# A change to a kernel

A Trainium2 kernel in raw Bass. Each change is traced through the code before it is run; then its result is given, and at the end why.

## The inputs

From the reference program:

~~~python
D_MODEL = 1024
BATCH = 1
SEQ = 1024
DEPTH = 1
DEC_BATCH = 8
DEC_SEQ = 4
PAST_LEN = 4096
PAGE_SIZE = 128
N_Q_HEADS = 8
N_KV_HEADS = 2
Q_PER_KV = N_Q_HEADS // N_KV_HEADS
HEAD_DIM = 64
ATTN_WIDTH = N_Q_HEADS * HEAD_DIM
KV_WIDTH = N_KV_HEADS * HEAD_DIM
CMP_BLOCK = 32
CMP_STRIDE = 16
CMP_RATIO = CMP_BLOCK // CMP_STRIDE
SLC_BLOCK = 64
N_SELECT = 16
WINDOW = 512
WIN_Q_BLOCK = 128
SLC_Q_BLOCK = 64
SSM_WIDTH = D_MODEL // 2
SSM_GROUP = 16
N_SSM_GROUPS = SSM_WIDTH // SSM_GROUP
SSM_STATE = 64
DT_MIN = 1e-3
DT_MAX = 1e-1
N_BUCKETS = 32
MAX_DISTANCE = 128
D_FF = 4 * D_MODEL
IN_SPLITS = (ATTN_WIDTH,) + (KV_WIDTH,) * 6 + (3 * N_Q_HEADS, SSM_WIDTH, D_MODEL, D_MODEL)
IN_WIDTH = sum(IN_SPLITS)
RMS_EPS = 1e-6
NEG_INF = -1e30
TINY = 1e-30
kernel_name = 'nsa_s5_parallel_hybrid_step'
~~~

The reference program's inputs, by name, type and shape:

~~~text
x_prompt: float32 [1, 1024, 1024]
x_sample: float32 [8, 4, 1024]
cache_k_cmp: float32 [1, 320, 128, 2, 64]
cache_v_cmp: float32 [1, 320, 128, 2, 64]
cache_k_slc: float32 [1, 320, 128, 2, 64]
cache_v_slc: float32 [1, 320, 128, 2, 64]
cache_k_win: float32 [1, 8, 512, 2, 64]
cache_v_win: float32 [1, 8, 512, 2, 64]
state_ssm_re: float32 [1, 8, 32, 64]
state_ssm_im: float32 [1, 8, 32, 64]
page_table: int32 [8, 32]
c_prompt: float32 [1, 1024]
c_sample: float32 [8, 1024]
rel_bias: float32 [32, 8]
w_ada: float32 [1, 1024, 6144]
b_ada: float32 [1, 6144]
g_norm_mix: float32 [1, 1024]
g_norm_mlp: float32 [1, 1024]
w_in: float32 [1, 1024, 3864]
cmp_pe: float32 [1, 2, 32, 64]
cmp_w1: float32 [1, 2, 32, 64, 64]
cmp_b1: float32 [1, 2, 64]
cmp_w2: float32 [1, 2, 64, 64]
ssm_lambda_re: float32 [1, 32, 64]
ssm_lambda_im: float32 [1, 32, 64]
ssm_log_dt: float32 [1, 32]
ssm_b_re: float32 [1, 32, 64, 16]
ssm_b_im: float32 [1, 32, 64, 16]
ssm_c_re: float32 [1, 32, 16, 64]
ssm_c_im: float32 [1, 32, 16, 64]
ssm_d: float32 [1, 512]
w_glu: float32 [1, 512, 512]
w_br_attn: float32 [1, 512, 1024]
w_br_ssm: float32 [1, 512, 1024]
w_out: float32 [1, 1024, 1024]
w_ff1: float32 [1, 1024, 4096]
w_ff2: float32 [1, 4096, 1024]
g_final: float32 [1024]
~~~

## The kernel

This version passes the check below. Parts that the changes do not touch are left out, as marked.

~~~python
from contextlib import ExitStack
import numpy as np
import concourse.bass as bass
from concourse import mybir
ALU = mybir.AluOpType
ACT = mybir.ActivationFunctionType
F32 = mybir.dt.float32
F32R = mybir.dt.float32r
I32 = mybir.dt.int32
U32 = mybir.dt.uint32
AXX = mybir.AxisListType.X
P = 128
D = 1024
KD = D // P
T = 1024
TB = T // P
NSEQ, TS = 8, 4
NS = NSEQ * TS
NT = T + NS
SL = NT // 3
HQ, G, R, HD = 8, 2, 4, 64
KVW = G * HD
# ... lines 23 to 25 left out
CHK = 16
WIN = 512
F = 4 * D
SSM = D // 2
SG, SI, SP = 32, 16, 64
# ... lines 31 to 37 left out
KV0 = HQ * HD
GN0 = KV0 + 6 * KVW
# ... lines 40 to 46 left out
def load_wait(eng, sem, n):
    eng.wait_ge(sem, 16 * n)
# ... lines 49 to 53 left out
    def sem(name):
        taken.append(nc.alloc_semaphore(name=f"{name}_{stage}"))
        return taken[-1]
# ... lines 57 to 63 left out
        mm = pe.matmul(out[g:g + 32, :], scT[:, k, :], w[:, k, :], start=(k < 4), stop=(k >= 4), skip_group_check=True)
# ... lines 65 to 67 left out
def stage_inputs(nc, e):
    NBLK = ADA_EARLY // 4
    with ExitStack() as c:
        sb = lambda n, s, d=F32: c.enter_context(nc.sbuf_tensor(n, s, d))
        sem = stage_semaphores(nc, c, "in")
# ... lines 73 to 101 left out
        def _(sp):
            for tb in range(TB + 1):
                n = tokens(tb)
                src = e.x_prompt[0, tb * P:(tb + 1) * P, :] if tb < TB else e.x_sample.rearrange("n t d -> (n t) d")
# ... lines 106 to 114 left out
        def _(act):
# ... lines 116 to 137 left out
            for tb in range(TB + 1):
                act.wait_ge(h_turned, 2 * tb + 1)
                out, src = turned_to(e.hT, tb, 0)
# ... lines 141 to 203 left out
        def _(dve):
# ... lines 205 to 220 left out
            for i in range(NBLK):
                if i:
                    for tb in range(3 * (i - 1), 3 * i):
                        dve.wait_ge(h_turned, 2 * tb + 2)
                        dve.tensor_copy(*turned_to(e.hT, tb, 1)).then_inc(h_kept[1], 1)
# ... lines 226 to 239 left out
            for k in range(KD // 2, KD):
                dve.tensor_scalar(e.hT[:, k, 0:T], e.hT[:, k, 0:T], amp[:, k, 0:1], e.mod[:, k, 0:1], ALU.mult, ALU.add).then_inc(modulated, 1)
# ... lines 242 to 249 left out
def stage_ssm(nc, e):
# ... lines 251 to 253 left out
    with ExitStack() as c:
        sb = lambda n, s, d=F32: c.enter_context(nc.sbuf_tensor(n, s, d))
        sem = stage_semaphores(nc, c, "ssm")
# ... lines 257 to 303 left out
        finrow = sb("finrow", [P, 4, P])
        x0row = finrow[:, 0:2, :]
# ... lines 306 to 317 stand in the diff
        NU = LC + TS
        NG3 = -(-SG // 3)
        U_FIRST = -(-SG // 6)
        G_ORDER = (0, 1, 4, 5, 2, 3, 6, 7)
        bank = e.bank
        @block.sync
        def _(sp):
# ... lines 325 to 330 left out
                sp.dma_start(x0row[:, i, :], s[0].rearrange("n (j g) p -> (n j) (g p)", g=2)).then_inc(S["x0_loaded"], 16)
            sp.dma_start(dT[:, :], e.ssm_d[0].rearrange("(g i) -> i g", i=SI), allow_slow_non_contiguous=True).then_inc(S["d_loaded"], 16)
# ... lines 333 to 338 stand in the diff
                sp.dma_start(Tm[SI * k:SI * (k + 1), :, k:LC, :], hall[:, :, 0:LC - k, :]).then_inc(S["toeplitz_loaded"], 16)
            sp.wait_ge(S["u_products"], LC + 1)
# ... lines 341 to 346 left out
            sp.dma_start(e.h_keep, e.hT[:, :, :]).then_inc(S["h_stored"], 16)
            load_wait(sp, e.states_stored, 4)
            load_wait(sp, S["h_stored"], 1)
            load_wait(sp, S["windows_moved"], 2)
        @block.gpsimd
        def _(pool):
# ... lines 353 to 365 left out
            while m < NCH:
                nj = NJ if 2 * m < NCH else H8
                if 2 * m == NCH:
                    pool.sem_inc(S["last_power"], 1)
# ... lines 370 to 387 left out
            pool.sem_inc(S["rotations_ready"], 1)
            pool.wait_ge(S["sample_inputs_done"], 1)
            pool.memset(Tm[:, :, :, :], 0.0).then_inc(S["toeplitz_cleared"], 1)
        @block.tensor
        def _(pe):
# ... lines 393 to 454 left out
            pe.wait_ge(S["g_ready"], 1)
# ... lines 456 to 467 left out
            for b in range(4):
                if b >= 2:
                    pe.wait_ge(S["lags_kept"], 2 * b - 2)
                for q in range(0, 8, 2):
                    j = 4 * b + q // 2
                    for part, (B, Fx) in enumerate(((BBre, Fre), (BBim, Fim))):
                        for h in range(2):
                            o = bank[4 + 2 * (b % 2) + h][0:SI, q // 2 * P:(q // 2 + 1) * P]
                            mm = pe.matmul(o, B[64 * h:64 * h + SP, j, :], Fx[64 * h:64 * h + SP, j, 0:LC, :].rearrange("p l o -> p (l o)"),
# ... lines 477 to 483 stand in the diff
                for j in range(NJ):
                    for h in range(2):
                        o = ci * P + j * NSEQ
# ... lines 487 to 494 stand in the diff
            for i in range(2):
                mm = pe.transpose(bank[0][:, (2 + i) * P:(3 + i) * P], xs[:, i, :, :].rearrange("p n j -> p (n j)"), ident[:, :])
# ... lines 497 to 502 stand in the diff
                for q in range(0, 8, 2):
# ... lines 504 to 556 left out
        def _(act):
# ... lines 558 to 600 left out
            for x in range(8):
                b, h = x // 2, x % 2
# ... lines 603 to 608 stand in the diff
                act.activation(Y[:, :, 8 * b + h:8 * b + 8:2, :], bank[4 + 2 * (b % 2) + h][:, :].rearrange("p (g k o) -> p k g o", g=4, k=LC),
                               ACT.Gelu_apprx_tanh).then_inc(S["y_gelu_done"], 1)
            act.wait_ge(S["y_done"], 8 + 2)
            for x in range(8):
                i, h = x // 2, x % 2
                act.activation(Ys[:, :, 2 * i + h:SG:8, :], bank[h][32 * i:32 * i + NSEQ, 0:256].rearrange("p (g k o) -> p k g o", g=4, k=TS),
# ... lines 615 to 624 left out
            for i in range(12):
                f, s = i // 3, i % 3
                act.wait_ge(S["gate_products"], i + 1)
                act.activation(e.ossmT[:, f, s * SL:(s + 1) * SL], bank[i % 4][:, 0:SL], ACT.Sigmoid).then_inc(S["gate_sigmoids"], 1)
        @block.vector
        def _(dve):
# ... lines 631 to 655 left out
            dve.sem_inc(S["angles_ready"], 1)
# ... lines 657 to 685 left out
            for i in range(2):
                src = bank[3 + i][:, :].rearrange("p (j g o) -> p j g o", g=2, o=SI)
# ... lines 688 to 704 left out
            dve.sem_inc(S["g_ready"], 1)
# ... lines 706 to 715 left out
            dve.sem_inc(S["tables_ready"], 1)
# ... lines 717 to 719 left out
            dve.wait_ge(S["last_power"], 1)
# ... lines 721 to 733 left out
            for half in range(2):
                j0 = half * H8
                jj = slice(j0, j0 + H8)
                dve.wait_ge(S["g_turned"], 4 * half + 4)
# ... lines 738 to 741 left out
                dve.wait_ge(S["inputs_done"], half + 1)
                for q in range(2):
# ... lines 744 to 748 left out
                    a, b = t0[:, 0:4, 1:E1], t1[:, 0:4, 1:E1]
                    link(tt(sr, br, rr, ALU.mult))
# ... lines 751 to 756 stand in the diff
                    dve.wait_ge(S["lags_kept"], 8)
                    tt(hall[:, :, 0, :], hall[:, :, 0, :], dI[:, :, :], ALU.add).then_inc(S["lags_ready"], 1)
# ... lines 759 to 768 left out
                tt(si, si, t0[:, :, :], ALU.add).then_inc(S["states_scanned"], 1)
                dve.wait_ge(S["states_scanned"], half + 1)
            dve.wait_ge(S["sample_inputs_done"], 1)
# ... lines 772 to 782 left out
            dve.wait_ge(S["last_states_turned"], 1)
            dve.tensor_copy(finrow[0:NJ, 0:2, :], bank[0][0:NJ, 0:2 * P].rearrange("p (c m) -> p c m", c=2)).then_inc(S["prompt_rows_kept"], 1)
            dve.wait_ge(S["prompt_rows_kept"], 1)
# ... lines 786 to 789 left out
def table_steps(nc, e, sb, sem):
    tab = sb("tab", [NB + 1, HQ])
    oh = sb("oh", [NB + 1, 2 * BW])
    line = sb("line", [HQ, BW])
    perow = sb("perow", [16, 2, P])
    peT = sb("peT", [P, 2, 16])
    b1row = sb("b1row", [1, 2, HD])
    ptab = sb("ptab", [P, NSEQ * 2], I32)
    pf = sb("pf", [P, NSEQ * 2])
    bias_table_loaded, masked_row_set, onehot_loaded, bias_products, line_kept, lines_stored, bias_tiles_loaded, cleared, near_bias_kept, cmp_weights_loaded, cmp_rows_loaded, pe_turned, cmp_bias_kept, cmp_bias_products, pages_loaded, row_index_step, queries_laid = (sem(n) for n in (
        "bias_table_loaded", "masked_row_set", "onehot_loaded", "bias_products", "line_kept", "lines_stored", "bias_tiles_loaded", "cleared", "near_bias_kept", "cmp_weights_loaded", "cmp_rows_loaded", "pe_turned", "cmp_bias_kept", "cmp_bias_products",
        "pages_loaded", "row_index_step", "queries_laid"))
    rb = nc.dram_tensor("bias_lines", (P, HQ, BW), F32, kind="Internal").ap()
    bank = e.bank
    line_ap = lambda off, ap: bass.AP(tensor=rb.tensor, offset=off, ap=ap)
    def loads(sp):
        sp.dma_start(tab[0:NB, :], e.rel_bias).then_inc(bias_table_loaded, 16)
        sp.dma_start(oh[:, :], e.onehot_in).then_inc(onehot_loaded, 16)
        for kv in range(2):
            sp.dma_start(perow[:, kv, :], e.cmp_pe[0, kv].rearrange("(a s) d -> a (s d)", s=2)).then_inc(cmp_rows_loaded, 16)
            sp.dma_start(b1row[:, kv, :], e.cmp_b1[:, kv, :]).then_inc(cmp_rows_loaded, 16)
        for kv in range(2):
            for j in range(2):
                sp.dma_start(e.w1T[:, kv, :, j, :], e.cmp_w1[0, kv, 16 * j:16 * j + 16].rearrange("(a s) d e -> (s d) a e", s=2))\
                  .then_inc(cmp_weights_loaded, 16)
            sp.dma_start(e.w2[:, kv, :], e.cmp_w2[0, kv]).then_inc(cmp_weights_loaded, 16)
        for sub in range(8):
            sp.dma_start(ptab[sub:P:8, :], bass.AP(tensor=e.page_table.tensor, offset=0, ap=[[1, 16], [16, 2 * NSEQ]]),
                         allow_slow_non_contiguous=True).then_inc(pages_loaded, 16)
    def store_line(sp, q):
        sp.wait_ge(line_kept, 1)
        sp.dma_start(rb[32 * q:32 * q + 32].rearrange("p h w -> h p w"), line[:, None, :].to_broadcast([HQ, 32, BW])).then_inc(lines_stored, 16)
    def spread(sp, m):
        if m == 0:
            load_wait(sp, lines_stored, 4)
            for i, dlt in enumerate((1, 0)):
                sp.dma_start(e.bt[:, :, i * P:(i + 1) * P], line_ap(255 - P * dlt, [[HQ * BW - 1, P], [BW, HQ], [1, P]])).then_inc(bias_tiles_loaded, 16)
            sp.wait_ge(cleared, 2)
        r = slice(32 * m, 32 * m + 32)
        sp.dma_start(e.btail[r, :], line_ap(127, [[BW, HQ], [HQ * BW - 1, TS], [1, P]])).then_inc(bias_tiles_loaded, 16)
        for t in range(TS):
            sp.dma_start(e.bcd[32 * m + t:32 * m + 32:TS, :], line_ap(142 - t, [[BW, HQ], [16, 8]]),
                         allow_slow_non_contiguous=True).then_inc(bias_tiles_loaded, 16)
        for b in range(2):
            a = TS * (4 * b + m)
            sp.dma_start(e.bnew[r, b, a:a + TS], line_ap(255, [[BW, HQ], [HQ * BW - 1, TS], [1, TS]])).then_inc(bias_tiles_loaded, 16)
    def loaded(sp):
        load_wait(sp, bias_tiles_loaded, 2 + 4 * 7)
        load_wait(sp, cmp_weights_loaded, 6)
    def clear(pool):
        pool.memset(e.bnew[:, :, :], NEG).then_inc(cleared, 1)
        pool.memset(e.qbd[:, :, :], 0.0).then_inc(cleared, 1)
    def queries(pool):
        pool.wait_ge(cleared, 2)
        for g in range(G):
            for r in range(R):
                a = (g * R + r) * TS
                ins = pool.tensor_copy(e.qbd[g * HD:(g + 1) * HD, :, a:a + TS],
                                       e.qT[g * HD:(g + 1) * HD, r, T:NT].rearrange("p (n t) -> p n t", t=TS))
                ins.then_inc(queries_laid, 1)
                pool.wait_ge(queries_laid, g * R + r + 1)
    def lines(pe):
        load_wait(pe, bias_table_loaded, 1)
        load_wait(pe, onehot_loaded, 1)
        pe.wait_ge(masked_row_set, 1)
        pe.matmul(bank[6][0:HQ, 0:BW], tab[:, :], oh[:, 0:BW], start=True, stop=True).then_inc(bias_products, 1)
        for i in range(16):
            y0 = BW + 96 - 16 * (i - 9)
            mm = pe.matmul(bank[7][:, i * HQ:(i + 1) * HQ], oh[:, y0:y0 + P], tab[:, :], start=True, stop=True)
        mm.then_inc(bias_products, 1)
        load_wait(pe, cmp_rows_loaded, 4)
        for kv in range(2):
            mm = pe.transpose(bank[7][:, 256 + kv * 16:256 + kv * 16 + 16], perow[:, kv, :], e.ident[0:16, 0:16])
        mm.then_inc(pe_turned, 1)
    def compressor_bias(pe):
        pe.wait_ge(line_kept, 1)
        pe.wait_ge(near_bias_kept, 1)
        pe.wait_ge(cmp_bias_kept, 1)
        load_wait(pe, cmp_weights_loaded, 6)
# ... lines 869 to 873 left out
        mm.then_inc(cmp_bias_products, 1)
    def near_bias(act):
        act.wait_ge(bias_products, 2)
        act.wait_ge(pe_turned, 1)
        act.activation(e.bc[:, :, :], bank[7][:, 0:16 * HQ].rearrange("p (c h) -> p h c", h=HQ), ACT.Copy).then_inc(near_bias_kept, 1)
    def mask_row(dve):
        dve.memset(tab[NB:NB + 1, :], NEG).then_inc(masked_row_set, 1)
    def keep_line(dve):
        dve.wait_ge(bias_products, 1)
        dve.tensor_copy(line[:, :], bank[6][0:HQ, 0:BW]).then_inc(line_kept, 1)
        dve.wait_ge(near_bias_kept, 1)
        dve.tensor_copy(peT[:, :, :], bank[7][:, 256:288].rearrange("p (c x) -> p c x", c=2)).then_inc(cmp_bias_kept, 1)
    def keep_compressor_bias(dve):
        dve.wait_ge(cmp_bias_products, 1)
        for kv in range(2):
            dve.tensor_copy(e.cbias[:, kv:kv + 1], bank[6][0:HD, kv:kv + 1]).then_inc(cmp_bias_kept, 1)
    def rows(dve):
        load_wait(dve, pages_loaded, 8)
        dve.tensor_copy(pf[:, :], ptab[:, :]).then_inc(row_index_step, 1)
        dve.wait_ge(row_index_step, 1)
        dve.tensor_scalar(pf[:, :], pf[:, :], 8.0, e.consts[:, C_SUB:C_SUB + 1], ALU.mult, ALU.add).then_inc(row_index_step, 1)
        dve.wait_ge(row_index_step, 2)
        dve.tensor_copy(e.rowidx[:, :], pf[:, :]).then_inc(row_index_step, 1)
    def rows_ready(pool):
        pool.wait_ge(row_index_step, 3)
# ... lines 899 to 905 stand in the diff
        e.at_pages = nc.sbuf_base
        turn_in = sb("turn_in", [P, 2, NT])
        rows = sb("rows", [P, 2, TB + 1, KVW])
        assert nc.sbuf_base >= e.at_pages + 2 * CHK * KVW * 4
        e.first_pages = nc.alloc_sbuf_tensor_at("first_pages", [P, 2, CHK * KVW], F32, offset=e.at_pages)
        hhi = sb("h_hi", [P, KD, NT], F32R)
        at_raw = nc.sbuf_base
        arena = sb("w_raw", [P, 2, KD, P])
        whi = sb("w_hi", [P, 2, KD, P], F32R)
        (t_loads, t_store_line, t_spread, t_loaded, t_clear, t_queries, t_lines, t_compressor_bias, t_near_bias, t_mask_row, t_keep_line,
         t_keep_compressor_bias, t_rows, t_rows_ready) = table_steps(nc, e, sb, sem)
        at_h = nc.sbuf_usable_end // 32 * 32 - (SSM // P) * NT * 4 - KD * NT * 4
        wlo = nc.alloc_sbuf_tensor_at("w_lo", [P, 2, KD, P], F32R, offset=at_raw)
        hlo = nc.alloc_sbuf_tensor_at("h_lo", [P, KD, NT], F32R, offset=at_h)
        h_hi, h_split, w_hi, w_split, products, kept, turned, rows_kept, values_laid, ones_set = (sem(n) for n in (
            "h_hi", "h_split", "w_hi", "w_split", "products", "kept", "turned", "rows_kept", "values_laid", "ones_set"))
        w_loaded = [sem(f"w_loaded{i}") for i in range(2)]
        rows_stored = [sem(f"rows_stored{i}") for i in range(2)]
        block = c.enter_context(nc.Block())
        win = e.w_in[0].rearrange("(k p) n -> p k n", p=P)
        bank = e.bank
        third = lambda s: slice(s * SL, (s + 1) * SL)
# ... lines 928 to 934 left out
        def _(sp):
            prompt_out = (e.p_k_cmp, e.p_v_cmp, e.p_k_slc, e.p_v_slc, e.p_k_win, e.p_v_win)
            sample_out = (e.s_k_cmp, e.s_v_cmp, e.s_k_slc, e.s_v_slc, e.s_k_win, e.s_v_win)
            for x in range(NX):
                if x >= 2:
                    sp.wait_ge(products, 3 * (x - 1))
                if NK <= x < NK + R:
                    for g in range(G):
# ... lines 943 to 949 stand in the diff
                if 3 <= x < 7:
                    t_store_line(sp, x - 3)
                if 4 <= x < 4 + NK:
                    j = x - 4
                    i = ROWS_OF[j]
                    sp.wait_ge(rows_kept, 3 * (j + 1))
                    first = 0 if i < 4 else TB - WIN // P
                    sp.dma_start(prompt_out[i][0, 0].rearrange("(b p) g d -> p b (g d)", p=P), rows[:, j % 2, first:TB, :]).then_inc(rows_stored[j % 2], 16)
                    if i < 4:
                        sp.dma_start(sample_out[i][0].rearrange("n t g d -> (n t) (g d)"), rows[0:NS, j % 2, TB, :]).then_inc(rows_stored[j % 2], 16)
                    else:
                        sp.dma_start(sample_out[i][0, :, WIN - TS:WIN].rearrange("n t g d -> n t (g d)"),
# ... lines 962 to 967 stand in the diff
        @block.gpsimd
        def _(pool):
            t_clear(pool)
            pool.memset(e.vslc[:, :, HD:2 * HD], 1.0).then_inc(ones_set, 1)
            pool.memset(e.vwin[:, :, HD:2 * HD], 1.0).then_inc(ones_set, 1)
            for b, (j, dst) in enumerate(((1, e.vslc), (3, e.vwin))):
                pool.wait_ge(rows_kept, 3 * (j + 1))
# ... lines 975 to 991 stand in the diff
                if x == 2:
                    t_lines(pe)
                if x == 8:
                    t_compressor_bias(pe)
                pe.wait_ge(w_split, x + 1)
                for s in range(3):
# ... lines 998 to 1000 left out
                    if n >= 4:
                        pe.wait_ge(kept, n - 3)
                    split_products(pe, bank[n % 4][:, 0:SL], whi[:, x % 2], wlo[:, x % 2], lambda k: hhi[:, k, third(s)], lambda k: hlo[:, k, third(s)],
                                   [(k, k) for k in range(KD)]).then_inc(products, 1)
                if 1 <= x <= NK:
                    j = x - 1
                    pe.wait_ge(kept, 3 * (j + 1))
# ... lines 1008 to 1017 left out
        def _(act):
# ... lines 1019 to 1021 left out
            for i, (s, k0) in enumerate(pieces):
                a, b = span_of[s, k0]
                act.activation(hhi[:, a:b, third(s)], e.hT[:, a:b, third(s)], ACT.Copy).then_inc(h_hi, 1)
                if i in (1, 2):
                    weights_hi(i - 1)
            for x in range(NX):
                for s in range(3):
# ... lines 1029 to 1037 stand in the diff
                    else:
                        if x >= 4:
                            act.wait_ge(turned, 3 * (2 * (x - 4) + 2))
                        ins = act.activation(turn_in[:, x // 2 if x < 4 else x % 2, third(s)], src[:, 0:SL], ACT.Copy)
                    ins.then_inc(kept, 1)
                    if s == 0 and 1 <= x < NX - 1:
# ... lines 1044 to 1047 left out
        def _(dve):
# ... lines 1049 to 1052 left out
            for i, (s, k0) in enumerate(pieces):
                a, b = span_of[s, k0]
                dve.wait_ge(h_hi, i + 1)
                dve.tensor_tensor(hlo[:, a:b, third(s)], e.hT[:, a:b, third(s)], hhi[:, a:b, third(s)], ALU.subtract).then_inc(h_split, 1)
# ... lines 1057 to 1078 left out
def stage_compress(nc, e):
    NPG = 2 * NSEQ
    NI = NPG + 2
    NCK = [PAST // CHK] * NPG + [T // CHK] * 2
    NH = [2] * NPG + [1] * 2
    first = [sum(4 * h for h in NH[:i]) for i in range(NI + 1)]
    with ExitStack() as c:
# ... lines 1086 to 1093 stand in the diff
        low = sb("low", [HD, 512])
        hid = sb("hid", [HD, G, 256])
        w1hi = sb("w1_hi", [P, 2, 8, 2, HD], F32R)
        w1lo = nc.alloc_sbuf_tensor_at("w1_lo", [P, 2, 8, 2, HD], F32R, offset=e.at_w1)
        pages_landed = [sem(f"pages_landed{i}") for i in range(2)]
# ... lines 1099 to 1104 left out
        bank = e.bank
        rows = [x.rearrange("a b (c s) g d -> (a b c) (s g d)", s=CHK) for x in (e.cache_k_cmp, e.cache_v_cmp)]
        by_group = lambda t: t.rearrange("p (g c) -> p g c", g=G)
        @block.sync
        def _(sp):
            for i, src in enumerate((e.p_k_cmp, e.p_v_cmp)):
                sp.wait_ge(turned, first[NPG + i - 1])
                for g in range(G):
                    sp.dma_start(byg[0:T // CHK, i, 0, g, :, :], src[0, 0].rearrange("(c s) g d -> c s g d", s=CHK)[:, :, g, :])\
                      .then_inc(prompt_rows_landed[i], 16)
        def regrouping(i, half):
            return (byg[:, i % 2, half, :, :, :].rearrange("p g s d -> p s g d"),
                    raw[i % 2][:, half, :].rearrange("p (s g d) -> p s g d", g=G, d=HD))
        @block.gpsimd
# ... lines 1119 to 1136 stand in the diff
                    dst, src = regrouping(i, half)
                    pool.tensor_copy(dst, src).then_inc(regrouped, 1)
                if i + 2 < NPG:
                    gather(i + 2)
        @block.tensor
        def _(pe):
            def second(i):
# ... lines 1144 to 1151 left out
                else:
                    for half in range(max(C // P, 1)):
                        m = min(C, P)
                        for g in range(G):
                            a = half * P + g * HD
                            mm = pe.matmul(o[0:m, a:a + HD], hid[:, g, half * P:half * P + m], e.w2[:, 1, :], start=True, stop=True)
                mm.then_inc(outputs_done, 1)
            def turn(i, b):
                m = min(NCK[i], P)
# ... lines 1161 to 1175 stand in the diff
            pe.wait_ge(hidden_cleared, 1)
            pe.wait_ge(w1_split, 1)
            for i in range(NI):
# ... lines 1179 to 1182 left out
                for sp in range(8):
                    if sp % 2 == 0:
                        pe.wait_ge(lo_kept, first[i] + (sp // 2 + 1) * NH[i])
# ... lines 1186 to 1200 left out
        def move(i, b, dst):
            m, half, sp2 = min(NCK[i], P), b % NH[i], b // NH[i]
            src = bank[(first[i] + b) % 4][:, 0:4 * m].rearrange("p (a g c) -> p a g c", a=2, g=G)
# ... lines 1204 to 1206 left out
        def _(act):
            def keep_hi(i, b):
                act.wait_ge(turned, first[i] + b + 1)
                if i >= 1 and b % NH[i] == 0:
                    act.wait_ge(pairs_done, 4 * (i - 1) + b // NH[i] + 1)
                src, to = move(i, b, xhi)
                act.activation(to, src, ACT.Copy).then_inc(hi_kept, 1)
# ... lines 1214 to 1218 left out
                act.activation(low[:, 0:G * C], bank[4 + i % 2][HD:P, 0:G * C], ACT.Copy).then_inc(low_kept, 1)
            def hidden(i):
# ... lines 1221 to 1228 stand in the diff
                    keep_low(i - 2)
                n = 4 * NH[i] if i < NI else 0
                for b in range(n):
                    keep_hi(i, b)
# ... lines 1233 to 1240 left out
        def _(dve):
            def keep_lo(i, b):
                dve.wait_ge(hi_kept, first[i] + b + 1)
                src, to = move(i, b, xlo)
                dve.tensor_tensor(to, src, move(i, b, xhi)[1], ALU.subtract).then_inc(lo_kept, 1)
# ... lines 1246 to 1252 left out
            def keep(i):
# ... lines 1254 to 1258 left out
                elif i == NPG + 1:
                    for g in range(G):
                        ins = dve.tensor_copy(e.vcp[:, 2 * g * HD:(2 * g + 1) * HD], o[0:C, g * HD:(g + 1) * HD])
                elif kv == 0:
                    ins = dve.tensor_copy(e.kcT[:, n, :], o[:, 0:C])
                else:
# ... lines 1265 to 1273 stand in the diff
                if i >= 3:
                    keep(i - 3)
                for b in range(n):
                    if b == 0 and i >= 2:
                        sums(i - 2)
                    keep_lo(i, b)
# ... lines 1280 to 1296 left out
def stage_prompt(nc, e):
# ... lines 1298 to 1341 left out
    with ExitStack() as c:
        sb = lambda n, s, d=F32: c.enter_context(nc.sbuf_tensor(n, s, d))
        sem = stage_semaphores(nc, c, "prompt")
# ... lines 1345 to 1366 left out
        bank, ps = e.bank, e.ps
# ... lines 1368 to 1375 left out
        def _(sp):
# ... lines 1377 to 1386 left out
            for j in range(NADA):
# ... lines 1388 to 1393 left out
                if j == 2 * R:
                    sp.dma_start(gscr, e.gates[:, T:NT]).then_inc(gates_stored, 16)
# ... lines 1396 to 1533 left out
        def _(act):
            def copies(u):
                n = U[u][5] // HQ if is_cmp(u) else P
                for y in range(-(-tiles[u] // 4)):
# ... lines 1538 to 1540 left out
                    src = turn_bank(x)[0:n, 0:(t1 - t0) * P].rearrange("p (t q) -> p t q", q=P)
# ... lines 1542 to 1581 left out
        def _(dve):
# ... lines 1583 to 1597 left out
            def maxima(u):
                qb, r, br, g, lo, n = U[u]
                dve.wait_ge(scores_done, u + 1)
                if br == CMP:
                    w = n // HQ
                    c0 = max(0, 8 * qb - 9)
                    rows = cmp_score(u).rearrange("p g (r n) -> p g r n", r=R)
# ... lines 1605 to 1644 left out
def stage_decode(nc, e):
    NR = 8
    NBAT, M = 2, 4
    W = PAST + NS
# ... lines 1649 to 1654 left out
    with ExitStack() as c:
        sb = lambda n, s, d=F32: c.enter_context(nc.sbuf_tensor(n, s, d))
        sem = stage_semaphores(nc, c, "decode")
# ... lines 1658 to 1693 left out
        bank = e.bank
        rows = [x.rearrange("a b (c s) g d -> (a b c) (s g d)", s=CHK) for x in (e.cache_k_slc, e.cache_v_slc)]
# ... lines 1696 to 1713 left out
        def _(pool):
            for x in range(NBAT * 16):
                kv, b, half, m = x // 16, x // 8 % 2, x // 4 % 2, x % 4
# ... lines 1717 to 1724 left out
        def _(pe):
            def keys(b, y):
                for m in range(M):
# ... lines 1728 to 1738 left out
                    for j in range(4):
                        src = kwin[m][:, j, :] if y == 0 else ring[4 * ((y - 1) // 4) + m][:, 4 * ((y - 1) % 4) + j, :]
# ... lines 1741 to 1751 left out
            def turn(b, y):
# ... lines 1753 to 1757 left out
                for t in range(4 * y, min(4 * y + 4, NTL)):
                    if t < TWIN:
                        pe.wait_ge(weights_scaled[b], 1)
                        src = Sc[b][:, t * P:(t + 1) * P]
                    elif t < TSLC:
                        pe.wait_ge(weights_scaled[b], 2)
                        a = (t - TWIN) * P
                        src = Sw[b][:, a:min(a + P, WIN + NS)]
                    else:
                        pe.wait_ge(weights_scaled[b], 3)
                        a = (t - TSLC) * P
                        src = Ss[b][:, a:min(a + P, W)]
# ... lines 1770 to 1863 left out
        def _(dve):
# ... lines 1865 to 1939 left out
            def outputs(b):
# ... lines 1941 to 1943 left out
                for g in range(G):
                    h = slice(g * HD, (g + 1) * HD)
                    dst = e.oT[h, :, T + 16 * b:T + 16 * b + 16].rearrange("p r (m t) -> p r m t", t=TS)
                    src = bank[6][h, 0:P].rearrange("p (m g r t) -> p g r m t", g=G, r=R, t=TS)[:, g]
# ... lines 1948 to 2002 left out
        mm = pe.matmul(out, whi[:, kw, :], xhi(kx), start=False, stop=(i == n - 1))
# ... lines 2004 to 2007 left out
def stage_tail(nc, e):
    FH, NQ = WK, F // P // WK
# ... lines 2010 to 2018 left out
    rows = lambda tb: P if tb < TB else NS
    groups = ((0, 1), (2, 3, 4), (5, 6, 7, 8))
    with ExitStack() as c:
        sem = stage_semaphores(nc, c, "tail")
# ... lines 2023 to 2062 left out
        bank = e.bank
# ... lines 2064 to 2083 left out
        def _(sp):
            for x in range(NLOAD):
# ... lines 2086 to 2107 left out
                else:
                    q, l = divmod(x - MLP0, FH + KD)
                    a = (q * FH + l) * P
                    src = w1[:, :, a:a + P] if l < FH else w2[:, q * FH:(q + 1) * FH, (l - FH) * P:(l - FH + 1) * P]
# ... lines 2112 to 2370 left out
        def _(dve):
# ... lines 2372 to 2414 left out
            def chained_samples(f):
                dve.tensor_tensor(by_token(tmp[:, :]), by_token(xT[:, f, T:NT]), wide(amp[:, f, 1:NC9]), ALU.mult).then_inc(scaled_samples, 1)
# ... lines 2417 to 2543 left out
def stages(nc, e):
    kept = ExitStack()
    e.ossmT = kept.enter_context(nc.sbuf_tensor("ossmT", [P, SSM // P, NT], F32, side="right"))
    with nc.sbuf_tensor("hT", [P, KD, NT], F32, side="right") as hT:
        e.hT = hT
        with nc.sbuf_tensor("wu", [P, KD, SSM], F32, side="right") as wu:
            e.wu = wu
# ... lines 2551 to 2566 stand in the diff
        e.bcd = sb("bcd", [P, 8])
        e.bnew = sb("bnew", [P, 2, NS])
        e.qbd = sb("qbd", [P, NSEQ, 32])
        e.gd = sb("gate_columns", [P, 2, 3])
# ... lines 2571 to 2578 stand in the diff
        e.w1T = sb2("w1T", [P, 2, 8, 2, HD])
        e.w2 = sb2("w2c", [HD, 2, HD])
        e.cbias = sb2("cbias", [HD, 8])
        stage_project(nc, e)
    with outer:
        with attn:
# ... lines 2585 to 2591 left out
def build(nc, ins, outs):
# ... lines 2593 to 2603 left out
    with ExitStack() as c:
        sb = lambda n, s, d=F32: c.enter_context(nc.sbuf_tensor(n, s, d))
        e.ps = c.enter_context(nc.psum_tensor("ps", [P, 8 * 512], F32))
        e.bank = [e.ps[:, 512 * i:512 * (i + 1)] for i in range(8)]
        sem = lambda n: c.enter_context(nc.semaphore(n))
# ... lines 2609 to 2615 stand in the diff
        e.ones = e.consts[:, C_ONES:C_ONES + P]
        e.condsum = e.consts[:, C_CSUM:C_CSUM + NC9]
# ... lines 2618 to 2629 left out
    parts, at = {}, 0
# ... lines 2631 to 2643 left out
    same = (i // 32 == t // 32) & ((i // 16) % 2 == (t // 16) % 2) & (i % 4 == t % 4)
# ... lines 2645 to 2687 left out
~~~

## The check

Each version is built for the chip and then run in the instruction-level simulator with its race detector on. The run must end, and the outputs must be finite and agree with the reference within bounds. A version can fail by a data race, a semaphore race, a deadlock, NaN or inf, wrong values, a read of memory that it has not written, or a refusal by the build. The simulator fills memory that was never written with NaN and refuses most reads of bytes that still belong to an earlier tile. The race detector takes semaphore waits and drains, with what follows from them, as order. Queue order serves between TensorE's matmuls and transposes, except in the row-tile case below; on another engine it does not order a compute instruction's write after an earlier compute instruction's read, whatever the distance. It also counts as data races, when nothing orders them, two engines on one PSUM bank and 32-partition quadrant, reads included; two matmuls from different row tiles of one tiling mode into one bank and quadrant; and two Pool instructions in which different Q7 cores both read or both write the same 16 partitions, the cores being counted from each operand's start partition. A wait on an engine's compute instruction covers its earlier compute instructions. Most reads of SBUF or PSUM bytes last written under another tensor's name are refused, padding included.

## Change 1, to the kernel above

~~~diff
--- before.py
+++ after.py
@@ -306,12 +306,14 @@
         Fim = sb("Fim", [P, NJ, LC + 1, SI])
         Fre = sb("Fre", [P, NJ, LC + 1, SI])
         UT = sb("UT", [P, SG, NCH + NSEQ])
+        wgate = sb("wgate", [P, KD, 3 * HQ])
         names = ("h_stored lam_loaded dt_loaded b_loaded c_loaded x0_loaded d_loaded glu_loaded u_products u_kept "
                  "u_turned u_turned_kept small_cleared lam_turned dt_spread x0_turned c_turned exp_done "
                  "magnitudes_ready angles_ready trig_done g_turned g_kept lags_done lags_kept toeplitz_loaded "
                  "inputs_done states_scanned y_done y_gelu_done sample_gelu_done last_states_ready last_states_kept "
                  "z_turned z_kept gate_products gate_sigmoids gated rotations_ready pool_chain dve_chain tables_ready "
-                 "toeplitz_cleared g_ready prompt_rows_kept last_states_turned sample_inputs_done lags_ready windows_moved last_power ").split()
+                 "toeplitz_cleared g_ready prompt_rows_kept last_states_turned sample_inputs_done lags_ready windows_moved last_power "
+                 "inputs_taken wgate_loaded head_gates_done head_gates_kept ").split()
         S = {n: sem(n) for n in names}
         block = c.enter_context(nc.Block())
         ident = e.ident
@@ -333,6 +335,7 @@
             for o, b in ((e.s_k_win, e.cache_k_win), (e.s_v_win, e.cache_v_win)):
                 sp.dma_start(o[0, :, 0:WIN - TS].rearrange("n w g d -> n (w g d)"), b[0, :, TS:WIN].rearrange("n w g d -> n (w g d)"))\
                   .then_inc(S["windows_moved"], 16)
+            sp.dma_start(wgate[:, :, :], e.w_in[0].rearrange("(k p) n -> p k n", p=P)[:, :, GN0:GN0 + 3 * HQ]).then_inc(S["wgate_loaded"], 16)
             sp.wait_ge(S["lags_ready"], 1)
             sp.wait_ge(S["toeplitz_cleared"], 1)
             for k in range(LC):
@@ -477,7 +480,7 @@
                                            start=(part == 0), stop=(part == 1))
                             if part and q == 6:
                                 mm.then_inc(S["lags_done"], 1)
-            pe.wait_ge(S["states_scanned"], 1)
+            pe.wait_ge(S["inputs_taken"], 1)
             inputs(1)
             pe.wait_ge(S["lags_kept"], 8)
             for ci in range(2):
@@ -487,8 +490,14 @@
                         mm = pe.matmul(bank[4][64 * h:64 * h + 64, o:o + NSEQ], ET[:, ci, j, 64 * h:64 * h + 64],
                                        UT[:, 2 * j + h, NCH:NCH + NSEQ], start=True, stop=True)
             mm.then_inc(S["sample_inputs_done"], 1)
-            for x in range(12):
-                pe.matmul(bank[5 + x % 3], ident, e.hT[:, x % KD, 0:512], start=True, stop=True)
+            load_wait(pe, S["wgate_loaded"], 1)
+            for s in range(3):
+                for k in range(KD):
+                    mm = pe.matmul(bank[5 + s][0:3 * HQ, 0:SL], wgate[:, k, :], e.hT[:, k, s * SL:(s + 1) * SL], start=(k == 0), stop=(k == KD - 1))
+                mm.then_inc(S["head_gates_done"], 1)
+            pe.wait_ge(S["inputs_taken"], 2)
+            for x in range(8):
+                pe.matmul(bank[2 + x % 2], ident, e.hT[:, x % KD, 0:512], start=True, stop=True)
             pe.wait_ge(S["last_states_ready"], 1)
             for i, s in enumerate((Sre, Sim)):
                 pe.transpose(bank[0][0:NJ, i * P:(i + 1) * P], s[:, :, NCH], ident[:, :])
@@ -497,6 +506,7 @@
             mm.then_inc(S["last_states_turned"], 1)
             load_wait(pe, S["toeplitz_loaded"], LC)
             pe.wait_ge(S["lags_kept"], 8)
+            pe.wait_ge(S["head_gates_kept"], 3)
             for b in range(4):
                 if b >= 2:
                     pe.wait_ge(S["y_gelu_done"], 2 * b - 2)
@@ -603,6 +613,9 @@
                 act.wait_ge(S["lags_done"], x + 1)
                 act.activation(hall[:, 8 * b + h:8 * b + 8:2, :, :], bank[4 + 2 * (b % 2) + h][0:SI, :].rearrange("p (g k o) -> p g k o", g=4, k=LC),
                                ACT.Copy).then_inc(S["lags_kept"], 1)
+            for s in range(3):
+                act.wait_ge(S["head_gates_done"], s + 1)
+                act.activation(e.gates[:, s * SL:(s + 1) * SL], bank[5 + s][0:3 * HQ, 0:SL], ACT.Sigmoid).then_inc(S["head_gates_kept"], 1)
             for x in range(8):
                 b, h = x // 2, x % 2
                 act.wait_ge(S["y_done"], x + 1)
@@ -751,6 +764,8 @@
                     link(tt(a, bi, ri, ALU.mult))
                     link(tt(si, bi, rr, ALU.mult))
                     link(tt(b, br, ri, ALU.mult))
+                    if q == 1:
+                        dve.sem_inc(S["inputs_taken"], 1)
                     link(tt(sr, sr, a, ALU.add))
                     link(tt(si, si, b, ALU.subtract))
                 if half:
@@ -899,7 +914,7 @@
     return loads, store_line, spread, loaded, clear, queries, lines, compressor_bias, near_bias, mask_row, keep_line, keep_compressor_bias, rows, rows_ready
 ROWS_OF = (2, 3, 4, 5, 0, 1)
 def stage_project(nc, e):
-    NK, NX = len(ROWS_OF), len(ROWS_OF) + R + 1
+    NK, NX = len(ROWS_OF), len(ROWS_OF) + R
     with ExitStack() as c:
         sb = lambda n, s, d=F32: c.enter_context(nc.sbuf_tensor(n, s, d))
         sem = stage_semaphores(nc, c, "proj")
@@ -943,7 +958,7 @@
                         a = Q0 + (g * R + x - NK) * HD
                         sp.dma_start(arena[:, x % 2, :, g * HD:(g + 1) * HD], win[:, :, a:a + HD]).then_inc(w_loaded[x % 2], 16)
                 else:
-                    a = KV0 + ROWS_OF[x] * KVW if x < NK else GN0
+                    a = KV0 + ROWS_OF[x] * KVW
                     sp.dma_start(arena[:, x % 2], win[:, :, a:a + P]).then_inc(w_loaded[x % 2], 16)
                 if x == 1:
                     t_loads(sp)
@@ -962,6 +977,7 @@
                                      rows[0:NS, j % 2, TB, :]).then_inc(rows_stored[j % 2], 16)
                 if x >= 7:
                     t_spread(sp, x - 7)
+            t_spread(sp, NX - 7)
             for i in range(2):
                 load_wait(sp, rows_stored[i], NK)
             t_loaded(sp)
@@ -975,17 +991,25 @@
                 for g in range(G):
                     pool.tensor_copy(dst[:, :, 2 * g * HD:(2 * g + 1) * HD], rows[:, j % 2, 0:TB, g * HD:(g + 1) * HD]).then_inc(values_laid, 1)
                 pool.tensor_copy(e.vnew[:, b, :], rows[0:NS, j % 2, TB, :]).then_inc(values_laid, 1)
-            pool.wait_ge(kept, 3 * (NK + R))
-            t_queries(pool)
             for i in range(2):
                 load_wait(pool, rows_stored[i], NK)
             pool.wait_ge(turned, 3 * NK)
             pool.wait_ge(values_laid, 6)
             t_rows_ready(pool)
-            key_rows = e.cache_k_cmp.rearrange("a b (c s) g d -> (a b c) (s g d)", s=CHK)
+            page_rows = [x.rearrange("a b (c s) g d -> (a b c) (s g d)", s=CHK) for x in (e.cache_k_cmp, e.cache_v_cmp)]
             for half in range(2):
-                pool.indirect_dma_start(e.first_pages[:, half, :], None, key_rows,
+                pool.indirect_dma_start(e.first_pages[:, half, :], None, page_rows[0],
                                         bass.IndirectOffsetOnAxis(ap=e.rowidx[:, half:half + 1], axis=0)).then_inc(e.first_pages_landed, 16)
+            load_wait(pool, e.first_pages_landed, 2)
+            for half in range(2):
+                pool.tensor_copy(e.first_by_group[:, half].rearrange("p g s d -> p s g d"),
+                                 e.first_pages[:, half, :].rearrange("p (s g d) -> p s g d", g=G, d=HD)).then_inc(e.first_regrouped, 1)
+            pool.wait_ge(e.first_regrouped, 2)
+            for half in range(2):
+                pool.indirect_dma_start(e.first_pages[:, half, :], None, page_rows[1],
+                                        bass.IndirectOffsetOnAxis(ap=e.rowidx[:, half:half + 1], axis=0)).then_inc(e.first_pages_landed, 16)
+            pool.wait_ge(kept, 3 * (NK + R))
+            t_queries(pool)
         @block.tensor
         def _(pe):
             for x in range(NX):
@@ -1029,9 +1053,7 @@
                     n = 3 * x + s
                     act.wait_ge(products, n + 1)
                     src = bank[n % 4]
-                    if x >= NK + R:
-                        ins = act.activation(e.gates[:, third(s)], src[0:3 * HQ, 0:SL], ACT.Sigmoid)
-                    elif x >= NK:
+                    if x >= NK:
                         ins = act.activation(e.qT[:, x - NK, third(s)], src[:, 0:SL], ACT.Copy, scale=HD ** -0.5)
                     elif x in (0, 2):
                         ins = act.activation(e.kT[:, x // 2, third(s)], src[:, 0:SL], ACT.Copy)
@@ -1086,8 +1108,8 @@
         sb = lambda n, s, d=F32: c.enter_context(nc.sbuf_tensor(n, s, d))
         sem = stage_semaphores(nc, c, "cmp")
         assert nc.sbuf_base == e.at_pages
-        sb("raw_keys", [P, 2, CHK * KVW])
-        raw = (e.first_pages, sb("raw_values", [P, 2, CHK * KVW]))
+        sb("first_pages_here", [P, 2, CHK * KVW])
+        raw = (sb("raw", [P, 2, CHK * KVW]), e.first_pages)
         byg = sb("byg", [P, 2, 2, G, CHK, HD])
         xhi = sb("x_hi", [P, 8, 512], F32R)
         xlo = sb("x_lo", [P, 8, 512], F32R)
@@ -1119,18 +1141,18 @@
         def _(pool):
             def gather(i):
                 n, kv = i // 2, i % 2
-                if i >= 2:
-                    pool.wait_ge(regrouped, 2 * (i - 1))
+                if i >= 3:
+                    pool.wait_ge(regrouped, 2 * (i - 2))
                 for half in range(2):
                     col = 2 * n + half
                     pool.indirect_dma_start(raw[i % 2][:, half, :], None, rows[kv],
                                             bass.IndirectOffsetOnAxis(ap=e.rowidx[:, col:col + 1], axis=0)).then_inc(pages_landed[i % 2], 16)
-            gather(1)
-            for i in range(NPG):
-                if i == 0:
-                    load_wait(pool, e.first_pages_landed, 2)
+            gather(2)
+            for i in range(1, NPG):
+                if i == 1:
+                    load_wait(pool, e.first_pages_landed, 4)
                 else:
-                    load_wait(pool, pages_landed[i % 2], 2 * (i // 2 + i % 2))
+                    load_wait(pool, pages_landed[i % 2], 2 * (i // 2))
                 if i >= 2:
                     pool.wait_ge(turned, first[i - 1])
                 for half in range(2):
@@ -1161,15 +1183,18 @@
                 y, half, sp2 = first[i] + b, b % NH[i], b // NH[i]
                 if b == 0 and i >= NPG:
                     load_wait(pe, prompt_rows_landed[i % 2], 2)
+                elif b == 0 and i == 0:
+                    pe.wait_ge(e.first_regrouped, 2)
                 elif b == 0:
-                    pe.wait_ge(regrouped, 2 * (i + 1))
+                    pe.wait_ge(regrouped, 2 * i)
+                x = e.first_by_group[:, half] if i == 0 else byg[0:m, i % 2, half]
                 if y >= 4:
                     pe.wait_ge(lo_kept, y - 3)
                 for a in range(2):
                     for g in range(G):
                         s = 2 * (2 * sp2 + a)
                         o = (a * G + g) * m
-                        mm = pe.transpose(bank[y % 4][:, o:o + m], byg[0:m, i % 2, half, g, s:s + 2, :].rearrange("p s d -> p (s d)"), e.ident[0:m, 0:m])
+                        mm = pe.transpose(bank[y % 4][:, o:o + m], x[:, g, s:s + 2, :].rearrange("p s d -> p (s d)"), e.ident[0:m, 0:m])
                 mm.then_inc(turned, 1)
             for b in range(4 * NH[0]):
                 turn(0, b)
@@ -1221,8 +1246,10 @@
                 C = NCK[i]
                 act.wait_ge(sums_done, i + 1)
                 act.activation(hid[:, :, 0:C - 1], hid[:, :, 0:C - 1], ACT.Silu, bias=e.cbias[:, i % 2:i % 2 + 1]).then_inc(hidden_done, 1)
+            for b in range(2):
+                keep_hi(0, b)
             act.activation(w1hi[:, :, :, :, :], e.w1T[:, :, :, :, :], ACT.Copy).then_inc(w1_hi_set, 1)
-            for b in range(4 * NH[0]):
+            for b in range(2, 4 * NH[0]):
                 keep_hi(0, b)
             for i in range(1, NI + 1):
                 if i >= 2:
@@ -1265,9 +1292,11 @@
                     ins = dve.tensor_copy(e.vc[:, n, :, :], o[:, 0:2 * P].rearrange("p (h f) -> p h f", h=2))
                 ins.then_inc(outputs_kept, 1)
             dve.memset(hid[:, :, :], 0.0).then_inc(hidden_cleared, 1)
+            for b in range(2):
+                keep_lo(0, b)
             dve.wait_ge(w1_hi_set, 1)
             dve.tensor_tensor(w1lo[:, :, :, :, :], e.w1T[:, :, :, :, :], w1hi[:, :, :, :, :], ALU.subtract).then_inc(w1_split, 1)
-            for b in range(4 * NH[0]):
+            for b in range(2, 4 * NH[0]):
                 keep_lo(0, b)
             for i in range(1, NI + 1):
                 n = 4 * NH[i] if i < NI else 0
@@ -2551,16 +2580,16 @@
             with nc.sbuf_tensor("xT", [P, KD, NT], F32, side="right") as xT:
                 e.xT = xT
                 stage_inputs(nc, e)
+            outer = ExitStack()
+            attn = ExitStack()
+            sb = lambda n, s, d=F32: attn.enter_context(nc.sbuf_tensor(n, s, d))
+            e.gates = sb("gates", [3 * HQ, NT])
             stage_ssm(nc, e)
-        outer = ExitStack()
-        attn = ExitStack()
-        sb = lambda n, s, d=F32: attn.enter_context(nc.sbuf_tensor(n, s, d))
         e.qT = sb("qT", [P, R, NT])
         e.kT = sb("kT", [P, 2, NT])
         e.vslc = sb("vslc", [P, TB, 3 * HD])
         e.vwin = sb("vwin", [P, TB, 3 * HD])
         e.vnew = sb("vnew", [NS, 2, KVW])
-        e.gates = sb("gates", [3 * HQ, NT])
         e.bt = sb("bt", [P, HQ, 2 * P])
         e.bc = sb("bc", [P, HQ, 16])
         e.btail = sb("btail", [P, P])
@@ -2571,8 +2600,11 @@
         e.rowidx = sb("rowidx", [P, NSEQ * 2], U32)
         e.kcp = sb("kcp", [P, T // CHK])
         e.vcp = sb("vcp", [T // CHK, 3 * HD])
+        at_compressed = nc.sbuf_base
         e.kcT = sb("kcT", [P, NSEQ, 256])
         e.vc = sb("vc", [P, NSEQ, 2, KVW])
+        assert nc.sbuf_base == at_compressed + 2 * G * CHK * HD * 4
+        e.first_by_group = nc.alloc_sbuf_tensor_at("first_by_group", [P, 2, G, CHK, HD], F32, offset=at_compressed)
         weights = ExitStack()
         sb2 = lambda n, s, d=F32: weights.enter_context(nc.sbuf_tensor(n, s, d))
         e.at_w1 = nc.sbuf_base
@@ -2609,7 +2641,7 @@
         e.states_stored, e.caches_stored = sem("states_stored"), sem("caches_stored")
         e.wu_loaded = sem("wu_loaded")
         e.x_stored = sem("x_stored")
-        e.first_pages_landed = sem("first_pages_landed")
+        e.first_pages_landed, e.first_regrouped = sem("first_pages_landed"), sem("first_regrouped")
         e.y_stored = [sem(f"y_stored{i}") for i in range(3)]
         e.consts = sb("consts", [P, NCONST])
         e.ident = e.consts[:, C_IDENT:C_IDENT + P]
~~~

### Trace

1. Hunks in order.
- SSM names: a `wgate` tile [128, 8, 24] (768 bytes a partition) and four semaphores.
- SSM sync: one DMA into `wgate`.
- SSM PE: `inputs(1)` waits on `inputs_taken`. Gate products go to banks 5, 6, 7. Eight dummy products go to banks 2 and 3. A wait on `head_gates_kept` precedes the y products.
- SSM ACT: three Sigmoids write `e.gates`. SSM DVE: `inputs_taken` is raised once per half.
- Project: NX falls from 11 to 10, the gate branch goes, and the last `t_spread` follows the loop. Pool gathers key pages, regroups them, gathers value pages, then lays queries.
- Compress: `raw` changes places, regroup counts start at item 1, item 0 is read from `first_by_group`, and two keeps move before the w1 split.
- Allocation: `gates` comes before `stage_ssm`; `first_by_group` lies over `kcT` and `vc`; `first_regrouped` is new.

2. `wgate`: who writes it before the read? SP issues the DMA before its waits on `lags_ready` and `toeplitz_cleared`. PE does `load_wait(pe, S["wgate_loaded"], 1)`, which is 16 from one DMA. Each row is 24 contiguous floats. All eight k slices are covered.

3. Gate products: SL = 1056/3 = 352 columns, under 512, and the output is partitions 0 to 23. Thirds start at 0, 352, 704 and end at 1056. start is at k=0 and stop at k=7, in one bank per s, so no group clears another. The operands are both F32. The Trainium skill's PSUM page makes two engines in one bank and quadrant a collision, so the neighbours matter. The lags used banks 4 to 7, and PE waits `lags_kept` 8 before the sample inputs and the gates. The sample inputs sit in bank 4, which the gates do not touch.

4. Can y overwrite gates that ACT is still reading? y uses banks 4 to 7, but PE waits `head_gates_kept` 3 before b = 0. ACT's three Sigmoids precede its y loop and depend only on `head_gates_done`. PE reaches those products with no wait on y, so there is neither a cycle nor an overlap.

5. `inputs_taken`: can `inputs(1)` overwrite banks that DVE still reads? LC = 8 and NCH = 128, so eight j of 128 columns, real and imaginary, fill four banks. The definition is left out. In q = 1 the printed reads `tt(si, bi, rr...)` and `tt(b, br, ri...)` precede `dve.sem_inc`; the following adds take only sr, si, a and b. Each multiply goes through `link`, whose body is left out. The dependent adds right after it need the products complete, and the same sem_inc form raises `tables_ready`. The printed lines show no bank read left over.

6. The dummies use banks 2 and 3 after `inputs_taken` 2. That needs DVE's half 1, which needs `inputs_done` 2 from `inputs(1)`, issued earlier on PE. No cycle appears. The next transposes use bank 0 and the upper halves of its columns, after `last_states_ready` as before.

7. Pool clears `Tm` after `sample_inputs_done`. That no longer implies `states_scanned` 1. Does a DVE read of half 0 lose cover? Half 1's DVE work of the same kind was not covered by that wait earlier either. The declaration of `Tm` is left out, and the printed lines show no conflict.

8. Space in SSM: `gates` adds 1056*4 = 4224 bytes and `wgate` 768, in all 4992. The total cannot be formed from the printed lines. `gates` is below the SSM tiles on the left stack, and `wu` is on the right, so the releases nest. In the projection the attention tiles sum to the same size in another order.

9. Projection with NX = 10: x = 0..5 loads key and value columns, x = 6..9 the queries, so no x reaches the removed gate columns. Spread: x = 7, 8, 9 gives m = 0, 1, 2, and the call after the loop gives NX-7 = 3. `t_loaded` expects 2 + 28, which is 2 plus four times 7 DMAs. Row stores need x = 4..9, all in range. `1 <= x < NX - 1` runs 1..8, preparing weights up to 9. DVE's loop is left out.

10. First gather: `first_pages` is 16384 bytes over `turn_in` (8448) and `rows` (9216), 17664 in all. Are the old users finished without the `kept` 30 wait? `turn_in` is written for x = 1, 3, 4, 5 and read by transposes; `turned` 18 closes those. Each `rows_stored` gets six DMAs, matching NK = 6, and these follow `rows_kept`. Pool's copies close at `values_laid` 6. x = 6..9 writes only `qT`.

11. Regroup: `load_wait` 2 means 32, with both DMAs landed and later ones not yet issued. The copies raise `first_regrouped` to 2. Pool waits for that, and only then gathers values over `first_pages`. The count becomes 64, and compress waits 4 for it. The destination is 2*2*16*64*4 = 16384 bytes; `kcT` is 8192 and `vc` 8192, equal. No printed projection line writes those two.

12. `t_queries` now runs last, after `kept` 30 = 3*(6+4). ACT's x = 9 supplies it, and ACT does not wait for Pool's queries.

13. Compress memory: `first_pages_here` reserves the old bytes while reads use the name `first_pages`. `raw` is first written by gather(2). The value gather still in flight, if any, writes only reserved bytes.

14. Compress counts. gather(3) waits regrouped 2, item 1, the last reader of raw[1]. gather(4) waits 4, item 2; gather(15) waits 26, items 1..13. Landed: i=2 waits 2 on sem 0, i=3 waits 2 on sem 1, i=15 waits 14 on sem 1, which has items 3..15 odd, seven pairs. PE waits 2*i: 2 at i=1, 30 at i=15. The `byg` reuse wait `turned` first[i-1] covers item i-2.

15. Item 0 on PE: `first_by_group[:, half]` is [128, 2, 16, 64], indexed like byg. DVE's `keep(0)` writes kcT over those bytes; does anything order that after the transposes? All of turn(0, b) precedes the second product on PE, and it reads moved data, so `outputs_done` closes it.

16. Moved keeps: ACT does b = 0, 1, then w1hi, then 2..7; DVE mirrors it. PE's y = 4 waits `lo_kept` 1 and y = 5 waits 2, both before the split. y = 6 waits 3, after w1_hi_set, which ACT reaches without PE beyond turn 1. It drains.

17. The counts and orders traced close. The riskiest new access is PE's early `inputs(1)` into banks DVE reads, closed by the `inputs_taken` increment after the last multiply; the other doubt is 4992 bytes in an SSM total that cannot be formed. The forecast is a pass.

Verdict before the run: it passes the check (chance of passing: 80 in 100).

### Result

The version failed with a data race.

~~~text
RaceCondition: Serialization hazard (Pool instruction with Q7 core 4 reading SBUF partitions 64-79 then Pool instruction with Q7 core 0 reading SBUF partitions 64-79): the earlier instruction completes at semaphore $104 >= 64 and engine Pool has only waited for $104 >= 32 when the current instruction issues; two Q7 cores both reading, or both writing, the same 16 SBUF partitions at the same time can corrupt data and hang the Pool engine (seen on trn2 hardware). Make the Pool engine wait for the earlier instruction's completion before it issues the current one.
Earlier instruction:
I-2169 :  PL DMACopy out=[dt.float32@first_pages_2025_set+2048:[[4096, 128], [1, 2048]]] in=[dt.float32@in_cache_v_cmp_set:[[2048, 2560], [1, 2048]], dt.uint32@rowidx_set+1:[[16, 128], [1, 1]], R[Pool_last_index_2167]] queue=qPoolDynamic mode=Copy oob_is_err=True cce_op=AluOpType.bypass single_packet=False ant_dge_precooked=False  update:S[first_pages_landed]+=16
Current instruction:
I-2180 :  PL TensorCopy wait:S[queries_laid_proj]>=4 out=[dt.float32@qbd_set+16400:[[256, 64], [32, 8], [1, 4]]] in=[dt.float32@qT_set+271360:[[4224, 64], [1, 32]]]  update:S[queries_laid_proj]++1
~~~

## Trying a fix

The earlier line is the second value gather, half = 1: it reads `rowidx` column 1 on 128 partitions, so core 4 reads 64-79. It completes at `first_pages_landed` 64, from four DMAs of 16. The current line is the fifth copy in `t_queries`, g = 1, r = 0, after `queries_laid` 4. Its source `qT` starts at partition 64, so core 0 reads 64-79. Pool has waited only for 32; `kept` orders ACT's work, not the gather. The change moved `t_queries` behind the gathers. A repair must order both value gathers before the g = 1 copies. A wait for four landings before `t_queries` covers all of them and leaves the gathers early. The printed regroup copies start at partition 0, where cores match the gathers.

~~~diff
--- before.py
+++ after.py
@@ -1010,4 +1010,5 @@
                                         bass.IndirectOffsetOnAxis(ap=e.rowidx[:, half:half + 1], axis=0)).then_inc(e.first_pages_landed, 16)
             pool.wait_ge(kept, 3 * (NK + R))
+            load_wait(pool, e.first_pages_landed, 4)
             t_queries(pool)
         @block.tensor
~~~

Waiting for 64 completes both value gathers before any query copy, so no core still reads `rowidx`. The gathers depend on no query copy, hence no cycle, and compress's later wait for the same count still holds. Each query copy is itself waited on before `gather(2)`. No bytes are added. The remaining risk is a fault in compress that the first stop hid; its printed counts and lifetimes close, so a pass is likely. Chance of passing: 88 in 100.

The patched version passed the check.

The pass confirms that the wait for 64 orders the value gathers before the query copies, so the patch cures the fault; the patched version was not run on a chip. It gives up any overlap of those gathers with the eight copies. The four g = 0 copies start at partition 0, like the gathers, so a wait placed before the g = 1 copies inside `queries` is another place, not tried. The try's "A repair must order both value gathers before the g = 1 copies" is too strict: laying the queries before the value gathers, with the wait that `queries` has after each copy, would also separate the two, as the order before the change did.

## Why change 1 failed

The deciding rule is in the message and in the check's text: two Pool instructions in which different Q7 cores both read the same 16 partitions need a wait or an explicit drain between them, the cores being counted from each operand's start partition. The kernel before the change ran `t_queries` first, and its last `queries_laid` wait (8) closed every copy before a gather was issued. By the message, this kind of hazard was seen on trn2 hardware.

The trace in hindsight. Step 12's "`t_queries` now runs last, after `kept` 30" is true, but the step stopped too early. It checked the supply from ACT and the absence of a cycle, and did not set the moved copies against Pool's own earlier instructions. Step 11 had already recorded that the landed count "becomes 64, and compress waits 4 for it", and step 13 spoke of "The value gather still in flight". Neither fact was carried to the copies issued between that gather and the compress wait. The patched version adds a wait for the same count just before these copies.

Step 17 repeated the miss: its "The counts and orders traced close" does not cover the order of Pool's copies after the value gathers, its "The riskiest new access is PE's early `inputs(1)`" is false, and its forecast of a pass was wrong. The order was plain in the diff: the `kept` wait and `t_queries` are deleted above the gathers and added below them, and in the printed kernel `e.qT[g * HD:(g + 1) * HD, r, T:NT]` shows the other start partition.

The counts recounted in steps 3, 9, 10, 11 and 14 hold.

To carry over. When a change puts one Pool instruction behind another, count the Q7 cores from the start partition of each operand, the index operand of an indirect DMA included. If different cores both read, or both write, the same 16 partitions, look between them for a Pool wait on the earlier instruction's completion, which for a DMA is its full count, or for an explicit drain.
